# A change to a kernel

A Trainium2 kernel in raw Bass. Each change is traced through the code before it is run; then its result is given, and at the end why.

## The inputs

From the reference program:

~~~python
D_MODEL = 2048
BATCH = 1
SEQ = 256
DEPTH = 1
HEAD_DIM = 128
DIL_GROUPS = ((128, 1), (512, 4), (2048, 16))
HEADS_PER_DIL_GROUP = 4
N_HEADS_A = HEADS_PER_DIL_GROUP * len(DIL_GROUPS)
N_HEADS_B = 4
WIDTH_A = N_HEADS_A * HEAD_DIM
WIDTH_B = N_HEADS_B * HEAD_DIM
A_OUT = HEADS_PER_DIL_GROUP * HEAD_DIM
D_IN = 3 * WIDTH_A + 3 * WIDTH_B + 2 * D_MODEL
D_FF = 5632
CONV_WIDTH = 3
PLE_DIM = 256
BLOCK = 128
RMS_EPS = 1e-6
ALIBI_MAX = 8.0
N_Q_HEADS = 16
N_KV_HEADS = 2
HEAD_DIM_2 = 64
Q_PER_KV = N_Q_HEADS // N_KV_HEADS
WINDOW = 128
ATTN_WIDTH = N_Q_HEADS * HEAD_DIM_2
KV_WIDTH = N_KV_HEADS * HEAD_DIM_2
SSM_GROUP = 16
SSM_GROUPS = 32
SSM_WIDTH = SSM_GROUP * SSM_GROUPS
SSM_STATE = 64
DT_MIN = 0.001
DT_MAX = 0.1
IN_COLS = ATTN_WIDTH + 2 * KV_WIDTH + SSM_WIDTH + 2 * D_MODEL
NEG_BIG = -1e30
_drawn_inputs = setup_inputs
def setup_inputs(seed=0):
    out = dict(first_inputs(seed))
    for name, value in second_inputs(seed + 1).items():
        if name != "x":
            out[name + "_2"] = value
    return out
def setup_inputs(seed=0):
    import zlib
    import numpy as np
    out = dict(_drawn_inputs(seed))
    spreads = {}
    factors = {'conv_b': 6.741,
     'attn_norm_g_2': 8.0,
     'b_in_2': 8.0,
     'attn_sinks_2': 8.0,
     'ssm_a_re_2': 64.0,
     'ssm_a_im_2': 64.0,
     'ssm_log_dt_2': 64.0,
     'ssm_b_re_2': 64.0,
     'ssm_b_im_2': 64.0,
     'ssm_c_re_2': 64.0,
     'ssm_c_im_2': 64.0,
     'b_glu_2': 8.0,
     'ffn_norm_g_2': 5.733,
     'conv_b_2': 8.0,
     'final_norm_g_2': 7.775}
    for name, (base, spread) in spreads.items():
        noise = np.random.default_rng([zlib.crc32(name.encode()), seed]).standard_normal(out[name].shape)
        drawn = base * np.exp(spread * noise) if base else spread * noise
        out[name] = __import__('jax').numpy.asarray(drawn.astype(out[name].dtype))
    for name, factor in factors.items():
        out[name] = (out[name] * factor).astype(out[name].dtype)
    return out
~~~

## The kernel

This version passes the check below. Parts that the changes do not touch are left out, as marked.

~~~python
import math
from contextlib import ExitStack
import numpy as np
import concourse.bass as bass
from concourse import mybir
F32 = mybir.dt.float32
F32R = mybir.dt.float32r
I32 = mybir.dt.int32
ALU = mybir.AluOpType
ACT = mybir.ActivationFunctionType
AX = mybir.AxisListType
P = 128
TOK = 256
D = 2048
DT = D // P
FF = 5632
FT = FF // P
EPS = 1e-6
NEG = -1e30
PIECE_KT = 4
GROUP = 256
RING = 4
CROSSED = ((0, 0), (1, 0), (0, 1), (1, 1), (0, 2), (0, 3), (1, 2), (1, 3))
ACROSS = tuple((s, j) for j in range(4) for s in range(2))
DILATIONS = (1, 4, 16)
QA, KA, VA, QB, KB, VB, GATE_A, GATE_B = 0, 12, 24, 36, 40, 44, 48, 64
HEADS_A, HEADS_B = 12, 4
HEADS_2, KV_2, HD_2 = 16, 2, 64
Q2, K2, V2, U2, GATE_AT, GATE_SSM, PROJ2 = 0, 8, 9, 10, 14, 30, 46
STATE_TILES, STATE_BLOCK, STATE_RING = 16, 4, 4
ORDER_2 = [U2, U2 + 2, K2] + list(range(Q2, K2, 2)) + list(range(GATE_AT, PROJ2, 2))
LEAD = 4
at_unit = lambda u: 8 + 4 * u
at_stick = lambda h: 43 + 6 * h
at_state = lambda n: 8 + 4 * n
at_head = lambda h: 22 + 3 * h
def which(place, count, n):
    return [u for u in range(count) if place(u) == n]
BLK = 384
TAB = {"dist0": (0, BLK), "dist1": (BLK, BLK), "dist2": (2 * BLK, BLK), "penb": (3 * BLK, BLK),
       "distw": (4 * BLK, BLK),
       "tri": (5 * BLK, P), "ident": (5 * BLK + P, P), "ones": (5 * BLK + 2 * P, P)}
TAB_COLS = 5 * BLK + 3 * P
SIN, COS, NEG_SIN = 0, 1, 2
STATE_IM, STATE_RE = 0, 1
# ... lines 46 to 53 left out
PAR_COLS = _at
class Stage:
    def __init__(self, name, slots, bodies, x, x_ready, evac):
        self.name, self.slots, self.bodies = name, slots, bodies
        self.x, self.x_ready, self.evac = x, x_ready, evac
        self.crossed, self.spare, self.late, self.hi_first = (), None, {}, None
        self.written_out = 1
        self.halves = False
        self.pieces = [-(-kt // PIECE_KT) for _, _, kt, _ in slots]
        self.ppb = sum(self.pieces)
        assert self.ppb % RING == 0
    def walk(self, first):
        crossed = self.crossed if first else ()
        return list(crossed) + [(s, j) for s, n in enumerate(self.pieces) for j in range(n) if (s, j) not in crossed]
    def through(self, i, s):
        if isinstance(i, int) and i == 0:
            return max(n for n, (at, _) in enumerate(self.walk(True)) if at == s) + 1
        return i * self.ppb + sum(self.pieces[:s + 1])
# ... lines 72 to 74 left out
    owner, before, last = [], [], {}
    for st in stages:
        st.piece0, st.group0, st.evac0 = piece, group, done[st.evac]
# ... lines 78 to 86 left out
    for st in stages:
        st.owner, st.before = owner, before
    return piece, group
def build(nc, a, out):
    with ExitStack() as ctx:
        def sb(name, shape, dt=F32, scope=ctx):
            return scope.enter_context(nc.sbuf_tensor(name, shape, dt))
        def sem(name):
            return ctx.enter_context(nc.semaphore(name))
        hT = sb("hT", [P, DT, TOK])
        with ExitStack() as scope:
            m2T = sb("m2T", [P, DT, TOK], scope=scope)
        act_x = sb("act_x", [P, 2, DT, TOK], F32R)
        act_hi, act_lo = act_x[:, 0, :, :], act_x[:, 1, :, :]
        w_raw = sb("w_raw", [P, RING, PIECE_KT, GROUP])
        sb("before_w_hi", [P, 48])
        w_hi = sb("w_hi", [P, RING, PIECE_KT, GROUP], F32R)
        sb("before_w_lo", [P, 32])
        w_lo = sb("w_lo", [P, RING, PIECE_KT, GROUP], F32R)
        tab = sb("tab", [P, TAB_COLS])
        par = sb("par", [P, PAR_COLS])
        pT = sb("pT", [P, 2, TOK])
        rstd = sb("rstd", [P, TOK])
        small_c = sb("small_c", [P, 2])
        half_b = sb("half_b", [P, PROJ2 - GATE_AT])
        sinks = sb("sinks", [P, HEADS_2])
        ssm, ssm_i = sb("ssm", [P, 30, STATE_TILES]), sb("ssm_i", [P, STATE_TILES], I32)
        sb("before_stages", [P, 8])
        half_bias = lambda j: half_b[:, j:j + 1]
        eps, one = small_c[:, 0:1], small_c[:, 1:2]
        def table(name):
            at, n = TAB[name]
            return tab[:, at:at + n]
        def param(name, j):
            return par[:, PAR[name][0] + j:PAR[name][0] + j + 1]
        def param_at(name, j):
            return par[:, bass.ds(PAR[name][0] + j, 1)]
        ident, ones, tri = table("ident"), table("ones"), table("tri")
        def over(kept, *buffers):
            with ExitStack() as scope:
                if kept:
                    sb(f"skip{len(names)}", [P, kept], scope=scope)
                names.append(kept)
                return [sb(*b, scope=scope) for b in buffers]
        names = []
        T = TOK
# ... lines 133 to 145 left out
        f_x, gate_y, gate_g, val_y = over(
            0, ("f_x", [P, 2, FT, T], F32R), ("gate_y", [P, 2, T]), ("gate_g", [P, 2, T]), ("val_y", [P, 2, T]))
        f_hi, f_lo = f_x[:, 0, :, :], f_x[:, 1, :, :]
        p_x, = over(2 * FT * T, ("p_x", [P, 2, 2, T], F32R))
        p_hi, p_lo = p_x[:, 0, :, :], p_x[:, 1, :, :]
# ... lines 151 to 161 left out
        twin = [ctx.enter_context(nc.psum_tensor(f"twin{i}", [P, 2, 2, TOK], F32)) for i in range(2)]
        bank = [t[:, 0, :, :].rearrange("p h t -> p (h t)") for t in twin]
        ps_a = [t[:, 1, :, :].rearrange("p h t -> p (h t)") for t in twin]
        ps_t = [ctx.enter_context(nc.psum_tensor(f"ps_t{i}", [P, 512], F32)) for i in range(2)]
        ps_o = ctx.enter_context(nc.psum_tensor("ps_o", [P, 512], F32))
        ps_n = ctx.enter_context(nc.psum_tensor("ps_n", [P, 512], F32))
        x_landed = [sem(f"x_landed{i}") for i in range(4)]
        par_landed, tab_landed, p_landed = sem("par_landed"), sem("tab_landed"), sem("p_landed")
# ... lines 170 to 172 left out
        hi_ready, lo_ready = sem("hi_ready"), sem("lo_ready")
# ... lines 174 to 176 left out
        split_ready = sem("split_ready")
        f_ready = sem("f_ready")
# ... lines 179 to 202 left out
        def cols(w, kt, x0, step, at=0):
            return (a[w], lambda i: i * (step // G * P) + at // G * P, kt, x0)
        def main_x(first):
            return lambda j: (split_ready, first + j + 1)
        G = GROUP
        SPLIT = {}
        at = 0
# ... lines 210 to 221 left out
        st_mix = Stage("mix", tiles("w_in", range(QB, QB + 36, 2)), 1, act_x, None, "dve")
# ... lines 223 to 228 left out
        st_down = Stage("down", quad("w_down", FT), 2, f_x, lambda j: (f_ready, 2 * j + 2), "act")
# ... lines 230 to 243 left out
        for st in (st_up, st_gate, st_up2):
# ... lines 245 to 254 left out
        def bodies(eng, st, body):
            for i in range(st.written_out):
                body(i, i == 0)
            if st.bodies > st.written_out:
                with eng.Fori(st.written_out, st.bodies) as i:
                    body(i, False)
        def bank_of(st, i, s):
            if st.spare and isinstance(i, int) and i == 0 and s < 2:
                return st.spare[s]
            return bank[(st.group0 + s) % 2]
        def halves_of(st, s):
            of = twin[(st.group0 + s) % 2]
            return of[:, :, 0, :], of[:, :, 1, :]
        def with_epilogue(eng, st, piece, epilogue, beside=None, carried=None, carry_at=None, ahead=0, late=None):
# ... lines 269 to 286 left out
        def _(sp):
            sp.dma_start(par[:, 0:DT], a["params"][:, 0:DT]).then_inc(first_landed, 16)
            for st in stages:
                def states(n):
                    for m in which(lambda m: at_state(m) - 2 if m >= STATE_RING else 6 + m // 2, STATE_TILES, n):
                        if m >= STATE_RING:
                            sp.wait_ge(x_used, m - STATE_RING + 1)
                        else:
                            sp.wait_ge(ple_used, 8)
                        sp.dma_start(bc_pad[:, m % STATE_RING, :, :], a["bc_pad"][:, m, :, :]
                                     ).then_inc(bc_landed[m % STATE_RING], 16)
                def body(i, first, st=st):
                    at_row = [col(i) if isinstance(i, int) else sp.snap(col(i)) for _, col, _, _ in st.slots]
                    for at, (s, j) in enumerate(st.walk(first)):
                        w, _, kt, _ = st.slots[s]
                        q = st.piece0 + i * st.ppb + at
                        k = at % RING
                        n = min(PIECE_KT, kt - j * PIECE_KT)
                        if not (first and st.piece0 + at < RING):
                            sp.wait_ge(lo_ready, q - RING + 1)
                            sp.sem_inc(slots_freed, 1)
                        c0 = j * PIECE_KT * GROUP
                        sp.dma_start(w_raw[:, k, 0:n, :].rearrange("p k n -> p (k n)"),
                                     w[bass.ds(at_row[s], P), c0:c0 + n * GROUP]).then_inc(raw_landed[k], 16)
                        if st is st_in2:
                            states(at)
                        if st is st_in and first and 1 <= at < 4:
                            if at == 1:
                                sp.wait_ge(x_landed[0], 16)
                            sp.dma_start(hT[:, 4 * at:4 * at + 4, :], a["xT"][:, 4 * at:4 * at + 4, :]
                                         ).then_inc(x_landed[at], 16)
                        if st is st_in and first and at == 3:
                            sp.dma_start(par[:, DT:], a["params"][:, DT:]).then_inc(par_landed, 16)
                        if st is st_in and first and at == 5:
                            sp.dma_start(tab[:, :], a["tables"]).then_inc(tab_landed, 16)
                        if st is st_mix and at == 0:
                            sp.dma_start(pT[:, :, :], a["pT"]).then_inc(p_landed, 16)
                bodies(sp, st, body)
            for c in range(4):
                sp.wait_ge(split_ready, at + c + 1)
                sp.dma_start(out[:, 4 * c:4 * c + 4, :], hT[:, 4 * c:4 * c + 4, :]).then_inc(stored, 16)
            sp.wait_ge(stored, 64)
        @block.tensor
        def _(pe):
            def mm(o, l, r, start, stop):
                return pe.matmul(o, l, r, start=start, stop=stop, skip_group_check=True)
            def stream(st, beside=None):
                both, xh, xl = st.x, st.x[:, 0, :, :], st.x[:, 1, :, :]
                def body(i, first):
                    for at, (s, j) in enumerate(st.walk(first)):
                        _, _, kt, x0 = st.slots[s]
                        ps = bank_of(st, i, s)
                        if j == 0 and isinstance(i, int):
                            before = st.before[st.group0 + i * len(st.slots) + s]
                            if before is not None:
                                eng, n = st.owner[before]
                                pe.wait_ge(evacuated[eng], n)
                        elif j == 0:
                            pe.wait_ge(evacuated[st.evac], st.evac0 + i * len(st.slots) + s - 1)
                        q = st.piece0 + i * st.ppb + at
                        k = at % RING
                        n = min(PIECE_KT, kt - j * PIECE_KT)
                        if first and s == 0 and st.hi_first is not None:
                            pe.wait_ge(hi_ready, q + 1)
                            for t in range(n):
                                if t % 2 == 0:
                                    pe.wait_ge(x_hi_ready, st.hi_first + 2 * j + t // 2 + 1)
                                for c in range(2):
                                    mm(ps[:, c * TOK:(c + 1) * TOK], w_hi[:, k, t, c * P:(c + 1) * P],
                                       xh[:, x0 + j * PIECE_KT + t, :], j == 0 and t == 0 and c == 0, False)
                            pe.wait_ge(lo_ready, q + 1)
                            for t in range(n):
                                for c in range(2):
                                    mm(ps[:, c * TOK:(c + 1) * TOK], w_lo[:, k, t, c * P:(c + 1) * P],
                                       xh[:, x0 + j * PIECE_KT + t, :], False, False)
                            pe.wait_ge(*st.x_ready(j))
                            for t in range(n):
                                for c in range(2):
                                    last = mm(ps[:, c * TOK:(c + 1) * TOK], w_hi[:, k, t, c * P:(c + 1) * P],
                                              xl[:, x0 + j * PIECE_KT + t, :], False, j == st.pieces[s] - 1 and t == n - 1)
                            last.then_inc(piece_used, 1)
                            if beside:
                                beside(at)
                            continue
                        if first and s == 0 and st.x_ready:
                            pe.wait_ge(*st.x_ready(j))
                        pe.wait_ge(hi_ready, q + 1)
                        for t in range(n):
                            x = x0 + j * PIECE_KT + t
                            for c in range(2):
                                o = ps[:, c * TOK:(c + 1) * TOK]
                                w = w_hi[:, k, t, c * P:(c + 1) * P]
                                if st.halves:
                                    mm(twin[(st.group0 + s) % 2][:, c, :, :], w, both[:, :, x, :], j == 0 and t == 0, False)
                                    continue
                                mm(o, w, xh[:, x, :], j == 0 and t == 0 and c == 0, False)
                                mm(o, w, xl[:, x, :], False, False)
                        pe.wait_ge(lo_ready, q + 1)
                        for t in range(n):
                            x = x0 + j * PIECE_KT + t
                            for c in range(2):
                                o = halves_of(st, s)[0][:, c, :] if st.halves else ps[:, c * TOK:(c + 1) * TOK]
                                last = mm(o, w_lo[:, k, t, c * P:(c + 1) * P],
                                          xh[:, x, :], False, j == st.pieces[s] - 1 and t == n - 1)
                        last.then_inc(piece_used, 1)
                        if isinstance(i, int) and beside:
                            beside(i * st.ppb + at)
                bodies(pe, st, body)
            def sum_squares(n):
                if n == 0:
                    pe.wait_ge(tab_landed, 16)
                if n == 2:
                    pe.wait_ge(quarters_added, 1)
                    mm(ps_n[:, 0:TOK], ones, eT[:, 0, :], True, False)
                    mm(ps_n[:, 0:TOK], ones, eT[:, 1, :], False, True).then_inc(sum_ready, 1)
# ... lines 402 to 408 left out
            def sums_beside(n):
                return lambda piece: sum_squares(n) if piece == {0: 7, 2: 9, 5: 3}[n] else None
            def turn_values(n):
                tile = (VA + 2 * n) if n < HEADS_A // 2 else VB + 2 * n - HEADS_A
                if n >= 2:
                    pe.wait_ge(v_kept, n - 1)
                for t in range(4):
                    last = pe.transpose(ps_t[n % 2][:, t * P:(t + 1) * P],
                                        proj1[:, tile + t // 2, (t % 2) * P:(t % 2) * P + P], ident)
                last.then_inc(v_turned, 1)
            def mixer_1(n):
                if n == 4:
                    pe.wait_ge(evacuated["dve"], st_mix.evac0)
                if n in (4, 5, 6):
                    turn_values(2 * n - 8)
# ... lines 424 to 539 left out
            stream(st_up, sums_beside(2))
            stream(st_down)
            stream(st_ple, lambda piece: sum_squares(3) if piece == 0 else None)
            stream(st_gate)
# ... lines 544 to 550 left out
            stream(st_down2)
            sum_squares(6)
        @block.scalar
        def _(act):
            def hi(st):
                def piece(i, j, s):
                    q = st.piece0 + i * st.ppb + j
                    k = j % RING
                    n = min(PIECE_KT, st.slots[s][2])
                    act.wait_ge(raw_landed[k], 16 * (st.piece0 // RING + j // RING + 1) + i * (16 * st.ppb // RING))
                    if not (isinstance(i, int) and q < RING):
                        act.wait_ge(piece_used, q - RING + 1)
                    act.activation(w_hi[:, k, 0:n, :], w_raw[:, k, 0:n, :], ACT.Copy).then_inc(hi_ready, 1)
                return piece
            def ahead(st, pieces):
                for at in pieces:
                    hi(st)(0, at, st.walk(True)[at][0])
            def stream(st, epilogue=None, beside=None, carried=None, carry_at=None, ahead=0, late=None):
                return with_epilogue(act, st, hi(st), epilogue, beside, carried, carry_at, ahead, late)
            def whole(st, i, s):
                act.wait_ge(piece_used, st.piece0 + st.through(i, s))
            def square(n, j, k, src):
                if not (n == 0 and isinstance(j, int) and j < 2):
                    act.wait_ge(sq_used, 8 * pooled(n) + j - 1)
                act.activation(sq_slot(n, k), src, ACT.Square).then_inc(sq_ready, 1)
            def copy_to(st, dst, norm=None):
                def ep(i, s):
                    whole(st, i, s)
                    pair = i * len(st.slots) + s
                    ps = bank_of(st, i, s)[:, :].rearrange("p (c t) -> p c t", c=2)
                    if norm is not None:
                        square(norm, pair, s % 2, ps)
                    act.activation(dst[:, bass.ds(2 * pair, 2), :], ps, ACT.Copy).then_inc(evacuated["act"], 1)
                return ep
            def square_residual(st, n, done, done0):
                def ep(i, s):
                    pair = i * len(st.slots) + s
                    act.wait_ge(done, done0 + pair + 1)
                    square(n, pair, s % 2, hT[:, bass.ds(2 * pair, 2), :])
                return ep
            def root(n):
                act.wait_ge(sum_ready, n + 1)
                act.activation(rstd[:, :], ps_n[:, 0:TOK], ACT.Sqrt, bias=eps[:, 0:1],
                               scale=1.0 / D).then_inc(std_ready, 1)
            def round_up(n, c):
# ... lines 596 to 605 left out
                elif n:
                    act.wait_ge(piece_used, (st_down if n == 3 else st).piece0)
                if gain is None:
                    act.activation(act_hi[:, 4 * c:4 * c + 4, :], hT[:, 4 * c:4 * c + 4, :], ACT.Copy).then_inc(x_hi_ready, 2)
                    return
                for t in range(4 * c, 4 * c + 4):
# ... lines 612 to 616 left out
            def norm_beside(n):
                def beside(piece):
                    if piece < 4:
                        round_up(n, piece)
                    if n == 2 and piece < 4 or n == 0 and 4 <= piece < 8:
                        for j in (2 * (piece % 4), 2 * (piece % 4) + 1):
                            square(n, j, j % 2, hT[:, 2 * j:2 * j + 2, :])
                    if piece == (7 if n else 11):
                        root(n)
                return beside
            def open_gates(st):
                def ep(i, s):
                    n = (st.group0 - st_mix.group0) + i * len(st.slots) + s
                    if st is st_mix and s < 6:
                        return
                    act.wait_ge(evacuated["dve"], st_mix.evac0 + n + 1)
                    x = proj1[:, bass.ds(QB + 2 * n, 2), :]
                    act.activation(x, x, ACT.Tanh, scale=0.5).then_inc(gates_open, 1)
                return ep
            def add_bias(st):
                def ep(i, s):
                    tile = ORDER_2[{st_in2: 0, st_in2b: 20, st_in2c: 21}[st] + s]
                    gate = tile >= GATE_AT
                    act.wait_ge(evacuated["dve"], st.evac0 + s + 1)
                    for c in range(2):
                        x = proj2[:, tile + c, :]
                        if gate:
                            last = act.activation(x, x, ACT.Tanh, scale=0.5, bias=half_bias(tile + c - GATE_AT))
                        else:
                            last = act.activation(x, x, ACT.Identity, bias=param("b_in_2", tile + c))
                    last.then_inc(biased_ready, 1)
                return ep
            def mixer_1(n):
                scale = 1.0 / math.sqrt(P)
                for p in which(lambda p: LEAD + 4 + p // 2 if p < 6 else at_stick(0) + LEAD - 1, 8, n):
                    tile = (VA + 2 * p) if p < HEADS_A // 2 else VB + 2 * p - HEADS_A
                    act.wait_ge(v_turned, p + 1)
                    act.activation(proj1[:, tile:tile + 2, :], ps_t[p % 2][:, :].rearrange("p (c t) -> p c t", c=2),
                                   ACT.Copy).then_inc(v_kept, 1)
                for u in which(lambda u: at_unit(u) + LEAD + 1, 8, n):
                    k = 3 * P * (u % 2 + 1)
# ... lines 658 to 666 left out
                for u in which(lambda u: at_unit(u) + LEAD + 5, 8, n):
                    k = 3 * P * (u % 2 + 1)
                    act.wait_ge(p_turned, u + 1)
                    if k > 512:
                        act.activation(pT_buf[:, 512:k], ps_t[1][:, 0:k - 512], ACT.Copy)
                    act.activation(pT_buf[:, 0:min(k, 512)], ps_t[0][:, 0:min(k, 512)], ACT.Copy).then_inc(pt_kept, 1)
                for u in which(lambda u: at_unit(u) + LEAD + 7, 8, n):
                    act.wait_ge(o_ready, u + 1)
                    act.activation(proj1[:, QA + u // 2, (u % 2) * P:(u % 2) * P + P], ps_o[:, 0:P],
                                   ACT.Copy).then_inc(o_kept, 1)
                for h in which(lambda h: at_stick(h) + LEAD + 6, HEADS_B, n):
                    act.wait_ge(ob_ready, h + 1)
                    act.activation(proj1[:, QB + h, :], ps_o[:, 0:TOK], ACT.Copy).then_inc(ob_kept, 1)
                for h in which(lambda h: at_stick(h) + LEAD + 1, HEADS_B, n):
                    act.wait_ge(zb_abs, h + 1)
# ... lines 682 to 687 left out
            def mixer_2(n, last_ple):
# ... lines 689 to 697 left out
                for m in which(lambda m: at_state(m) + LEAD - 1, STATE_TILES, n):
# ... lines 699 to 712 left out
                    act.activation(cz_t[:, m % 2, 0, :], c_im, ACT.Copy, scale=col(6))
                    act.activation(cz_t[:, m % 2, 1, :], c_im, ACT.Copy, scale=col(5)).then_inc(out_scaled, 1)
                for h in which(lambda h: at_head(h) + LEAD + 1, HEADS_2, n):
                    act.wait_ge(s_max, 8 + h + 1)
# ... lines 717 to 723 left out
                for h in which(lambda h: at_head(h) + LEAD + 6, HEADS_2, n):
                    act.wait_ge(p_turned, 8 + h + 1)
                    act.activation(pT2_buf, ps_t[1][:, 0:BLK], ACT.Copy).then_inc(pt_kept, 1)
                for h in which(lambda h: at_head(h) + LEAD + 3, HEADS_2, n):
                    b, o = s2_buf[:, h % 2, :], 16 * (h % 2)
                    act.wait_ge(recip_ready, 8 + h + 1)
                    act.activation(b[:, 0:P], b[:, 0:P], ACT.Copy, scale=small2[:, o + 10:o + 11])
                    act.activation(b[:, P:BLK], b[:, P:BLK], ACT.Copy, scale=small2[:, o + 11:o + 12]).then_inc(p_norm, 1)
                for h in which(lambda h: at_head(h) + LEAD + 8, HEADS_2, n):
                    if h % 2:
                        act.wait_ge(o_ready, 8 + h // 2 + 1)
                        act.activation(proj2[:, Q2 + h // 2, :], ps_n[:, 0:TOK], ACT.Copy).then_inc(o_kept, 1)
            def gelu_gate(st, base, func):
                def ep(i, s):
                    if st.halves:
                        whole(st, i, s)
                        if not (isinstance(i, int) and base + i == 0):
                            act.wait_ge(f_ready if s else gate_act, base + i)
                        act.activation((val_y if s else gate_y)[:, :, :], halves_of(st, s)[1], ACT.Copy
                                       ).then_inc(half_kept, 1)
# ... lines 744 to 746 left out
                    if not (isinstance(i, int) and base + i == 0):
                        act.wait_ge(f_ready, base + i)
                    act.activation(gate_g[:, :, :], gate_y[:, :, :], func).then_inc(gate_act, 1)
                return ep
# ... lines 751 to 766 left out
            def beside_up(piece):
                if piece in (5, 7):
                    round_up(2, (piece - 1) // 2)
                if piece in (7, 8):
                    for c in (2 * piece - 14, 2 * piece - 13):
                        x = slice(4 * c, 4 * c + 4)
                        act.activation(eT[:, x, :], hT[:, x, :], ACT.Square).then_inc(quarter_squared, 1)
                if piece == 13:
                    root(2)
# ... lines 776 to 788 left out
            def ple(i, s):
                whole(st_gate, i, s)
                n = i * 2 + s
                if not (isinstance(i, int) and n == 0):
                    act.wait_ge(ple_used, n)
                act.activation(sg[:, :, :], bank_of(st_gate, i, s)[:, :].rearrange("p (c t) -> p c t", c=2),
                               ACT.Sigmoid).then_inc(evacuated["act"], 1)
                if s or not isinstance(i, int) or i:
                    square(4, n - 1, (s - 1) % 2, hT[:, bass.ds(2 * n - 2, 2), :])
# ... lines 798 to 801 left out
            def last_bias():
                bias(0, 18)
                bias(0, 19)
# ... lines 805 to 808 left out
            def glu(i, s):
                whole(st_glu, i, s)
                dst, func = (glu_v, ACT.Identity) if s < 2 else (glu_g, ACT.Sigmoid)
                for c in range(2):
                    last = act.activation(dst[:, 2 * (s % 2) + c, :],
                                          bank_of(st_glu, i, s)[:, c * TOK:(c + 1) * TOK],
                                          func, bias=param("b_glu_2", 2 * s + c))
                last.then_inc(evacuated["act"], 1)
# ... lines 817 to 821 left out
            last = stream(st_down2, square_residual(st_down2, 6, evacuated["dve"], st_down2.evac0), None, last)
            act.preload_act_table(ACT.Sqrt)
            last()
            root(6)
        @block.vector
        def _(dve):
            def lo(st):
                def piece(i, j, s):
                    q = st.piece0 + i * st.ppb + j
                    k = j % RING
                    n = min(PIECE_KT, st.slots[s][2])
                    dve.wait_ge(hi_ready, q + 1)
                    dve.tensor_tensor(w_lo[:, k, 0:n, :], w_raw[:, k, 0:n, :], w_hi[:, k, 0:n, :].bitcast(F32),
                                      ALU.subtract).then_inc(lo_ready, 1)
                return piece
            def ahead(st, pieces):
                for at in pieces:
                    lo(st)(0, at, st.walk(True)[at][0])
            def stream(st, epilogue=None, beside=None, carried=None, carry_at=None, ahead=0):
                return with_epilogue(dve, st, lo(st), epilogue, beside, carried, carry_at, ahead)
            def whole(st, i, s):
                dve.wait_ge(piece_used, st.piece0 + st.through(i, s))
            def split(src, hi, lo):
                dve.tensor_copy(hi, src)
                dve.drain()
                return dve.tensor_tensor(lo, src, hi.bitcast(F32), ALU.subtract)
            def root(n):
                dve.wait_ge(std_ready, n + 1)
                dve.reciprocal(rstd[:, :], rstd[:, :])
                dve.drain()
            over_tokens = rstd[:, :].unsqueeze(1).to_broadcast([P, 2, TOK])
            def round_off(n, c):
                dve.wait_ge(x_hi_ready, {0: 0, 2: 8, 3: 16, 4: 24, 5: 32}[n] + 2 * c + 2)
                gain = {0: "g_mix_pre", 2: "g_ffn_pre", 3: None, 4: "attn_norm_g_2", 5: "ffn_norm_g_2"}[n]
                if gain is None:
                    x = slice(4 * c, 4 * c + 4)
                    dve.tensor_tensor(act_lo[:, x, :], hT[:, x, :], act_hi[:, x, :].bitcast(F32),
                                      ALU.subtract).then_inc(split_ready, 1)
                    return
                for t in range(4 * c, 4 * c + 4):
                    last = dve.scalar_tensor_tensor(out=act_lo[:, t, :], in0=hT[:, t, :], scalar=param(gain, t),
                                                    in1=act_hi[:, t, :].bitcast(F32), op0=ALU.mult, op1=ALU.subtract)
                last.then_inc(split_ready, 1)
            def round_off_beside(n, ahead=None):
                def beside(piece):
                    if piece < 3:
                        if ahead and piece < 2:
                            ahead(piece + 2)
                        round_off(n, piece + 1)
                    if piece == 7 and n != 3:
                        root(n)
                return beside
            def normed(src, n, c, parts=1):
                k = 4 // parts
                over = rstd[:, :].unsqueeze(1).to_broadcast([P, k, TOK])
                for at in range(0, 4, k):
                    x, t = slice(4 * c + at, 4 * c + at + k), tmp[:, c % 2, at:at + k, :]
                    dve.wait_ge(gained, 8 * n + 2 * c + (at + k) // 2)
                    dve.tensor_tensor(t, src[:, x, :], over, ALU.mult)
                    dve.drain()
                    dve.tensor_tensor(hT[:, x, :], hT[:, x, :], t, ALU.add).then_inc(resid_ready, k // 2)
            def scaled_to(st, dst, pair0=0):
                def ep(i, s):
                    whole(st, i, s)
                    t = (pair0 + i * len(st.slots) + s) * 2
                    dve.tensor_tensor(dst[:, bass.ds(t, 2), :],
                                      bank_of(st, i, s)[:, :].rearrange("p (c t) -> p c t", c=2),
                                      over_tokens, ALU.mult).then_inc(evacuated["dve"], 1)
                return ep
# ... lines 891 to 928 left out
            MAG, ZR, ZI, NZR, NZI, POW = 1, 5, 6, 7, 8, 14
# ... lines 930 to 934 left out
                def ts(o, x, s1, s2, op0, op1=None):
                    dve.tensor_scalar(o, x, s1, s2, op0, op1) if op1 is not None else dve.tensor_scalar(o, x, s1, None, op0)
                    dve.drain()
                def tt(o, x, y, op):
                    dve.tensor_tensor(o, x, y, op)
                    dve.drain()
                def stt(o, x, s, y, op0, op1):
                    dve.scalar_tensor_tensor(out=o, in0=x, scalar=s, in1=y, op0=op0, op1=op1)
                    dve.drain()
# ... lines 944 to 1120 left out
            def gated_sum(st, proj, gate0, gate1, open_gate, opened):
                n_pair = len(st.slots) // 2
                def ep(i, s):
# ... lines 1124 to 1132 left out
                    if s % 2:
# ... lines 1134 to 1141 left out
                        if s % 4 == 3:
                            last.then_inc(split_ready, 1)
                return ep
            def conv(dst, ps, w, b, tile, half_tiles):
                for c in range(2):
                    x, y = ps[:, c, :], dst[:, c, :]
                    dve.tensor_scalar(y, x, param_at(w, 2 * half_tiles + tile + c), param_at(b, tile + c), ALU.mult, ALU.add)
                for back in (1, 2):
                    dve.drain()
                    for c in range(2):
                        x, y = ps[:, c, 0:TOK - back], dst[:, c, back:]
                        last = dve.scalar_tensor_tensor(out=y, in0=x, scalar=param_at(w, (2 - back) * half_tiles + tile + c),
                                                        in1=y, op0=ALU.mult, op1=ALU.add)
                return last
            def scaled_pairs(st, at):
                def ep(i, s):
                    whole(st, i, s)
                    t = ORDER_2[at + s]
                    dve.tensor_tensor(proj2[:, t:t + 2, :], bank_of(st, i, s)[:, :].rearrange("p (c t) -> p c t", c=2),
                                      over_tokens, ALU.mult).then_inc(evacuated["dve"], 1)
                return ep
            def ffn(st, base, w, b, tiles, value_conv):
                def ep(i, s):
                    whole(st, i, s)
                    if st.halves:
                        pair, y = halves_of(st, s)[0], (val_y if s else gate_y)
                        dve.wait_ge(half_kept, st.half0 + 2 * i + s + 1)
                        dve.tensor_tensor(pair, pair, y[:, :, :], ALU.add)
                        dve.drain()
                    else:
                        pair = bank_of(st, i, s)[:, :].rearrange("p (c t) -> p c t", c=2)
                    if s == 0 or value_conv:
                        dve.tensor_tensor(pair, pair, over_tokens, ALU.mult)
                        dve.drain()
                    if s == 0:
                        conv(gate_y, pair, w, b, 2 * i, tiles).then_inc(evacuated["dve"], 1)
                        return
                    if value_conv:
                        conv(val_y, pair, w, b, 2 * i + FT, tiles).then_inc(evacuated["dve"], 1)
                        dve.drain()
                        dve.wait_ge(gate_act, base + i + 1)
                        dve.tensor_tensor(val_y[:, :, :], val_y[:, :, :], gate_g[:, :, :], ALU.mult)
                    else:
                        dve.tensor_tensor(val_y[:, :, :], pair, over_tokens, ALU.mult).then_inc(evacuated["dve"], 1)
                        dve.drain()
                        dve.wait_ge(gate_act, base + i + 1)
                        dve.tensor_tensor(val_y[:, :, :], val_y[:, :, :], gate_g[:, :, :], ALU.mult)
                    dve.drain()
                    split(val_y[:, :, :], f_hi[:, bass.ds(2 * i, 2), :], f_lo[:, bass.ds(2 * i, 2), :]).then_inc(f_ready, 1)
                return ep
            def add_to_residual(st):
                def ep(i, s):
                    whole(st, i, s)
                    h = hT[:, bass.ds((i * len(st.slots) + s) * 2, 2), :]
                    dve.tensor_tensor(h, h, bank_of(st, i, s)[:, :].rearrange("p (c t) -> p c t", c=2),
                                      ALU.add).then_inc(evacuated["dve"], 1)
                return ep
            def ple(i, s):
                n = i * 2 + s
                dve.wait_ge(evacuated["act"], st_gate.evac0 + n + 1)
                h = hT[:, bass.ds(2 * n, 2), :]
                dve.tensor_tensor(sg[:, :, :], sg[:, :, :], eT[:, bass.ds(2 * n, 2), :], ALU.mult)
                dve.drain()
                dve.tensor_tensor(h, h, sg[:, :, :], ALU.add).then_inc(ple_used, 1)
# ... lines 1206 to 1210 left out
            def beside_in(piece):
                if 1 <= piece < 4:
                    round_off(0, piece)
                if piece == 11:
                    root(0)
# ... lines 1216 to 1222 left out
            dve.wait_ge(ob_kept, HEADS_B)
            split(proj1[:, QA:QA + 4, :], y_hi[:, 0:4, :], y_lo[:, 0:4, :]).then_inc(split_ready, 1)
            split(proj1[:, QB:QB + 4, :], y_hi[:, 4:8, :], y_lo[:, 4:8, :]).then_inc(split_ready, 1)
            last = stream(st_rest, scaled_to(st_rest, proj1, QB // 2 + 18), None, last)
            last = stream(st_branch, gated_sum(st_branch, proj1, GATE_A, GATE_B, gates_open, 16), None, last)
# ... lines 1228 to 1245 left out
                    dve.wait_ge(quarter_squared, c + 2)
                    dve.tensor_tensor(eT[:, 4 * c:4 * c + 4, :], eT[:, 4 * c:4 * c + 4, :],
                                      eT[:, 4 * c + 4:4 * c + 8, :], ALU.add)
                    dve.drain()
                if piece == 9:
                    dve.tensor_tensor(eT[:, 0:4, :], eT[:, 0:4, :], eT[:, 8:12, :], ALU.add)
                    dve.drain()
                    dve.tensor_tensor(eT[:, 0:2, :], eT[:, 0:2, :], eT[:, 2:4, :], ALU.add).then_inc(quarters_added, 1)
                if piece == 13:
                    root(2)
            last = stream(st_up, ffn(st_up, 0, "conv_w", "conv_b", 2 * FT, True), beside_up, ahead=4)
            def beside_down(n):
                if n == 4:
                    dve.wait_ge(p_landed, 16)
                    dve.drain()
                    split(pT[:, :, :], p_hi[:, :, :], p_lo[:, :, :]).then_inc(split_ready, 1)
                if n in (8, 16, 24, 32):
                    discretize(n // 8 - 1)
            last = stream(st_down, None, beside_down, last)
            def fed(c):
                normed(m2T, 1, c)
            def beside_ple(piece):
                if piece == 4:
                    root(3)
                if piece == 6:
                    fed(0)
            stream(st_ple, None, beside_ple)
            ahead(st_gate, (0,))
            round_off(3, 0)
            def beside_gate(piece):
                if piece == 0:
                    fed(1)
                if piece == 1:
                    round_off(3, 1)
                if piece == 2:
                    fed(2)
                if piece == 3:
                    round_off(3, 2)
                    fed(3)
                if piece == 5:
                    round_off(3, 3)
# ... lines 1287 to 1289 left out
            dve.wait_ge(y_act, 1)
            split(proj2[:, U2:U2 + 4, :], x2_hi[:, 8:12, :], x2_lo[:, 8:12, :]).then_inc(split_ready, 1)
            def beside_glu(piece):
                if piece in (1, 3):
                    c = piece // 2
                    if c == 0:
                        dve.wait_ge(o_kept, 16)
                    split(proj2[:, Q2 + 4 * c:Q2 + 4 * c + 4, :], x2_hi[:, 4 * c:4 * c + 4, :],
                          x2_lo[:, 4 * c:4 * c + 4, :]).then_inc(split_ready, 1)
            stream(st_glu, None, beside_glu, last)
            def gate_glu(piece):
                if piece == 2:
                    dve.wait_ge(evacuated["act"], st_glu.evac0 + 4)
                    dve.tensor_tensor(glu_v[:, :, :], glu_v[:, :, :], glu_g[:, :, :], ALU.mult)
                    dve.drain()
                    split(glu_v[:, :, :], x2_hi[:, 12:16, :], x2_lo[:, 12:16, :]).then_inc(split_ready, 1)
            last = stream(st_in2c, scaled_pairs(st_in2c, 21), gate_glu)
            last = stream(st_branch2, gated_sum(st_branch2, proj2, GATE_AT, GATE_SSM, biased_ready, 23), None, last)
            last_out = stream(st_out2, add_to_residual(st_out2), None, last, 0)
            def up_beside(piece):
                if piece < 4:
                    round_off(5, piece)
                if piece == 2:
                    last_out()
                    dve.drain()
                if piece == 7:
                    root(5)
# ... lines 1317 to 1320 left out
            for c in range(4):
                for t in range(4):
                    h = hT[:, 4 * c + t, :]
                    last = dve.scalar_tensor_tensor(out=h, in0=h, scalar=param("final_norm_g_2", 4 * c + t),
                                                    in1=rstd[:, :], op0=ALU.mult, op1=ALU.mult)
                last.then_inc(split_ready, 1)
        @block.gpsimd
        def _(pool):
# ... lines 1329 to 1342 left out
            def rotations(n):
                both = [P, 2, 16, 16]
                fine_sin, fine_cos = (turns[:, i, 0, n, :].unsqueeze(1).unsqueeze(1).to_broadcast(both) for i in (SIN, COS))
                coarse = turns[:, :, 1, n, :].unsqueeze(3).to_broadcast(both)
                sin_cos, t = rot[:, n % 2, SIN:COS + 1, :], turn_t[:, :, :]
                pool.drain()
                pool.tensor_tensor(sin_cos.rearrange("p i (a b) -> p i a b", b=16), coarse, fine_cos, ALU.mult)
                pool.tensor_tensor(t.rearrange("p i (a b) -> p i a b", b=16), coarse, fine_sin, ALU.mult)
                pool.drain()
                s, c = rot[:, n % 2, SIN, :], rot[:, n % 2, COS, :]
                pool.tensor_tensor(c, c, t[:, SIN, :], ALU.subtract)
                pool.tensor_tensor(s, s, t[:, COS, :], ALU.add).then_inc(rot_ready, 1)
# ... lines 1355 to 1367 left out
            def add_gained(n, src, gain, st):
                def scale(j):
                    pool.wait_ge(evacuated["act"], st.evac0 + j + 1)
                    for t in (2 * j, 2 * j + 1):
                        last = pool.tensor_scalar(src[:, t, :], src[:, t, :], param(gain, t), None, ALU.mult)
                    last.then_inc(gained, 1)
                add_squares(n, scale)
# ... lines 1375 to 1393 left out
    def put(name, v):
        at, n = TAB[name]
        t[:, at:at + n] = v
# ... lines 1397 to 1408 left out
    def put(name, x, rows=1):
        at, n = PAR[name]
        t[:, at:at + n] = np.asarray(x).reshape(rows * n // rows, P).T
# ... lines 1412 to 1420 left out
def padded(v):
    bc = np.zeros((P, STATE_TILES, 4, P), np.float32)
    for i, part in enumerate(("re", "im")):
        vb, vc = np.asarray(v[f"ssm_b_{part}_2"])[0], np.asarray(v[f"ssm_c_{part}_2"])[0]
        for g in range(32):
            ch, st = slice(16 * (g % 8), 16 * (g % 8) + 16), slice(64 * (g % 2), 64 * (g % 2) + 64)
            bc[ch, g // 2, i, st] = vb[g].T
            bc[st, g // 2, 2 + i, ch] = vc[g].T
    return bc
def grouped(w):
    rows, n = w.shape
    return np.ascontiguousarray(w.reshape(rows // P, P, n // GROUP, GROUP).transpose(2, 1, 0, 3)).reshape(
        n // GROUP * P, rows // P * GROUP)
WEIGHTS = ["w_in", "w_branch_a", "w_branch_b", "w_out", "w_up", "w_down", "w_ple_in", "w_ple_gate",
           "w_in_2", "w_glu_2", "w_branch_attn_2", "w_branch_ssm_2", "w_out_2", "w_up_2", "w_down_2"]
def kernel(**inputs):
    import concourse.bacc as bacc
    from concourse.bass_utils import run_bass_kernel_spmd
    def turned(x, tiles):
        return np.ascontiguousarray(np.asarray(x).reshape(TOK, tiles, P).transpose(2, 1, 0))
# ... lines 1441 to 1445 left out
    a = {k: nc.dram_tensor(f"in_{k}", v.shape, mybir.dt.from_np(v.dtype), kind="ExternalInput").ap()
         for k, v in arrays.items()}
    out = nc.dram_tensor("out_T", (P, DT, TOK), F32, kind="ExternalOutput").ap()
# ... lines 1449 to 1453 left out
~~~

## The check

Each version is built for the chip and then run in the instruction-level simulator with its race detector on. The run must end, and the outputs must be finite and agree with the reference within bounds. A version can fail by a data race, a semaphore race, a deadlock, NaN or inf, wrong values, a read of memory that it has not written, or a refusal by the build. The simulator fills memory that was never written with NaN and refuses most reads of bytes that still belong to an earlier tile.

## Change 1, to the kernel above

~~~diff
--- before.py
+++ after.py
@@ -20,6 +20,9 @@
 PIECE_KT = 4
 GROUP = 256
 RING = 4
+ROW = GROUP + 16
+SLOT = PIECE_KT * ROW + 4
+HI_OFF, LO_OFF, STAGE_OFF = (0, 0, 0)
 CROSSED = ((0, 0), (1, 0), (0, 1), (1, 1), (0, 2), (0, 3), (1, 2), (1, 3))
 ACROSS = tuple((s, j) for j in range(4) for s in range(2))
 DILATIONS = (1, 4, 16)
@@ -99,19 +102,23 @@
         act_x = sb("act_x", [P, 2, DT, TOK], F32R)
         act_hi, act_lo = act_x[:, 0, :, :], act_x[:, 1, :, :]
         w_raw = sb("w_raw", [P, RING, PIECE_KT, GROUP])
-        sb("before_w_hi", [P, 48])
-        w_hi = sb("w_hi", [P, RING, PIECE_KT, GROUP], F32R)
-        sb("before_w_lo", [P, 32])
-        w_lo = sb("w_lo", [P, RING, PIECE_KT, GROUP], F32R)
+        if HI_OFF:
+            sb("before_w_hi", [P, HI_OFF])
+        w_hi_ring = sb("w_hi", [P, RING * SLOT], F32R)
+        if LO_OFF:
+            sb("before_w_lo", [P, LO_OFF])
+        w_lo_ring = sb("w_lo", [P, RING * SLOT], F32R)
+        w_hi, w_lo = ([ring[:, k * SLOT:k * SLOT + PIECE_KT * ROW].rearrange("p (t g) -> p t g", g=ROW) for k in range(RING)]
+                      for ring in (w_hi_ring, w_lo_ring))
         tab = sb("tab", [P, TAB_COLS])
         par = sb("par", [P, PAR_COLS])
-        pT = sb("pT", [P, 2, TOK])
         rstd = sb("rstd", [P, TOK])
         small_c = sb("small_c", [P, 2])
         half_b = sb("half_b", [P, PROJ2 - GATE_AT])
         sinks = sb("sinks", [P, HEADS_2])
         ssm, ssm_i = sb("ssm", [P, 30, STATE_TILES]), sb("ssm_i", [P, STATE_TILES], I32)
-        sb("before_stages", [P, 8])
+        if STAGE_OFF:
+            sb("before_stages", [P, STAGE_OFF])
         half_bias = lambda j: half_b[:, j:j + 1]
         eps, one = small_c[:, 0:1], small_c[:, 1:2]
         def table(name):
@@ -319,8 +326,9 @@
                             sp.dma_start(par[:, DT:], a["params"][:, DT:]).then_inc(par_landed, 16)
                         if st is st_in and first and at == 5:
                             sp.dma_start(tab[:, :], a["tables"]).then_inc(tab_landed, 16)
-                        if st is st_mix and at == 0:
-                            sp.dma_start(pT[:, :, :], a["pT"]).then_inc(p_landed, 16)
+                        if st is st_down and isinstance(i, int) and at == 0:
+                            sp.wait_ge(f_ready, 22)
+                            sp.dma_start(val_y[:, :, :], a["pT"]).then_inc(p_landed, 16)
                 bodies(sp, st, body)
             for c in range(4):
                 sp.wait_ge(split_ready, at + c + 1)
@@ -352,17 +360,17 @@
                                 if t % 2 == 0:
                                     pe.wait_ge(x_hi_ready, st.hi_first + 2 * j + t // 2 + 1)
                                 for c in range(2):
-                                    mm(ps[:, c * TOK:(c + 1) * TOK], w_hi[:, k, t, c * P:(c + 1) * P],
+                                    mm(ps[:, c * TOK:(c + 1) * TOK], w_hi[k][:, t, c * P:(c + 1) * P],
                                        xh[:, x0 + j * PIECE_KT + t, :], j == 0 and t == 0 and c == 0, False)
                             pe.wait_ge(lo_ready, q + 1)
                             for t in range(n):
                                 for c in range(2):
-                                    mm(ps[:, c * TOK:(c + 1) * TOK], w_lo[:, k, t, c * P:(c + 1) * P],
+                                    mm(ps[:, c * TOK:(c + 1) * TOK], w_lo[k][:, t, c * P:(c + 1) * P],
                                        xh[:, x0 + j * PIECE_KT + t, :], False, False)
                             pe.wait_ge(*st.x_ready(j))
                             for t in range(n):
                                 for c in range(2):
-                                    last = mm(ps[:, c * TOK:(c + 1) * TOK], w_hi[:, k, t, c * P:(c + 1) * P],
+                                    last = mm(ps[:, c * TOK:(c + 1) * TOK], w_hi[k][:, t, c * P:(c + 1) * P],
                                               xl[:, x0 + j * PIECE_KT + t, :], False, j == st.pieces[s] - 1 and t == n - 1)
                             last.then_inc(piece_used, 1)
                             if beside:
@@ -375,7 +383,7 @@
                             x = x0 + j * PIECE_KT + t
                             for c in range(2):
                                 o = ps[:, c * TOK:(c + 1) * TOK]
-                                w = w_hi[:, k, t, c * P:(c + 1) * P]
+                                w = w_hi[k][:, t, c * P:(c + 1) * P]
                                 if st.halves:
                                     mm(twin[(st.group0 + s) % 2][:, c, :, :], w, both[:, :, x, :], j == 0 and t == 0, False)
                                     continue
@@ -386,7 +394,7 @@
                             x = x0 + j * PIECE_KT + t
                             for c in range(2):
                                 o = halves_of(st, s)[0][:, c, :] if st.halves else ps[:, c * TOK:(c + 1) * TOK]
-                                last = mm(o, w_lo[:, k, t, c * P:(c + 1) * P],
+                                last = mm(o, w_lo[k][:, t, c * P:(c + 1) * P],
                                           xh[:, x, :], False, j == st.pieces[s] - 1 and t == n - 1)
                         last.then_inc(piece_used, 1)
                         if isinstance(i, int) and beside:
@@ -560,7 +568,7 @@
                     act.wait_ge(raw_landed[k], 16 * (st.piece0 // RING + j // RING + 1) + i * (16 * st.ppb // RING))
                     if not (isinstance(i, int) and q < RING):
                         act.wait_ge(piece_used, q - RING + 1)
-                    act.activation(w_hi[:, k, 0:n, :], w_raw[:, k, 0:n, :], ACT.Copy).then_inc(hi_ready, 1)
+                    act.activation(w_hi[k][:, 0:n, 0:GROUP], w_raw[:, k, 0:n, :], ACT.Copy).then_inc(hi_ready, 1)
                 return piece
             def ahead(st, pieces):
                 for at in pieces:
@@ -831,7 +839,7 @@
                     k = j % RING
                     n = min(PIECE_KT, st.slots[s][2])
                     dve.wait_ge(hi_ready, q + 1)
-                    dve.tensor_tensor(w_lo[:, k, 0:n, :], w_raw[:, k, 0:n, :], w_hi[:, k, 0:n, :].bitcast(F32),
+                    dve.tensor_tensor(w_lo[k][:, 0:n, 0:GROUP], w_raw[:, k, 0:n, :], w_hi[k][:, 0:n, 0:GROUP].bitcast(F32),
                                       ALU.subtract).then_inc(lo_ready, 1)
                 return piece
             def ahead(st, pieces):
@@ -1258,7 +1266,7 @@
                 if n == 4:
                     dve.wait_ge(p_landed, 16)
                     dve.drain()
-                    split(pT[:, :, :], p_hi[:, :, :], p_lo[:, :, :]).then_inc(split_ready, 1)
+                    split(val_y[:, :, :], p_hi[:, :, :], p_lo[:, :, :]).then_inc(split_ready, 1)
                 if n in (8, 16, 24, 32):
                     discretize(n // 8 - 1)
             last = stream(st_down, None, beside_down, last)
~~~

### Trace

1. Hunks in order.
- Constants: `ROW` = 272, `SLOT` = 4*272+4 = 1092, and all three offsets are 0.
- Allocation: `w_hi` and `w_lo` become lists of four views into flat rings of 4368 words. The three pads and `pT` go.
- SP: the `pT` load leaves `st_mix`. It now writes `val_y` at piece 0 of `st_down`, after `sp.wait_ge(f_ready, 22)`.
- PE: five operands become `w_hi[k][:, t, ...]` or `w_lo[k][:, t, ...]`.
- ACT: the `hi` output becomes `w_hi[k][:, 0:n, 0:GROUP]`.
- DVE: `lo` uses the same views.
- DVE: `split` in `beside_down(4)` reads `val_y` instead of `pT`.

2. Space. Each ring grows from 4096 to 4368 words, so the two grow by 544. The pads give back 48+32+8 = 88 and `pT` gives back 512. The net is -56 words, or -224 bytes per partition. The offsets are 0, so no zero-width tensor is allocated. The space total shrinks.

3. Ring views. Slot k covers words 1092k to 1092k+1087. For k=0 this is 0..1087, for k=1 it is 1092..2179, and for k=3 it is 3276..4363, inside 4368. Each view holds 4 rows of 272. Producers fill columns 0:256, and PE reads `c*P:(c+1)*P`, at most column 255. The unwritten 16 columns and 4 trailing words are never read. In `hi`, `lo` and PE the list index is the Python remainder of a piece number within the body. Every stage has `self.ppb % RING == 0`, so the slots keep their phase.

4. Operand rules. The later dimensions step 272 words and 1 word inside one partition, and dim 0 still supplies the partitions. All starts are multiples of 4 bytes, which meets the element alignment in the Trainium skill's "SBUF — State Buffer". ACT still writes F32R, DVE still bitcasts the hi values to F32, and PE reads F32R in SBUF. The ring's `piece_used`, `hi_ready` and `lo_ready` waits are unchanged.

5. Does `val_y` overlap the split's outputs? `f_x` takes 2*FT*T words, followed by `gate_y` (2T), `gate_g` (2T) and `val_y` (2T). `p_x` starts after 2*FT*T and takes 4T words, so `p_hi` lies on `gate_y` and `p_lo` on `gate_g`. `val_y` begins exactly at the end of `p_x`, so the split does not overwrite its source. The DMA shape [P,2,256] matches the old destination.

6. Can the DMA overwrite `val_y` too early? The last `ffn` epilogue of `st_up` (i=21, s=1) multiplies into `val_y`, drains, and ends with `split(val_y[:, :, :], ...).then_inc(f_ready, 1)`. The base is 0 and there are 44/2 = 22 bodies, so value 22 is this final split. The increment sits on the subtraction, the last reader, after the copy and a drain. The WAR hazard is closed by that count. The DMA's full 16 on `p_landed` then precedes the DVE read.

7. Who permits value 22? The epilogue is carried: `last = stream(st_up, ffn(...), beside_up, ahead=4)`, then `last = stream(st_down, None, beside_down, last)`. The 22nd increment is therefore issued by DVE inside the `st_down` stream. ACT's last GELU work, which DVE awaits through `gate_act`, belongs to the corresponding ACT stream, whose call is not printed.

8. What has SP issued when it waits? At `st_down` i=0, at=0 it issues the weight DMA for q = piece0, and the next lines are the new wait and the `val_y` load. Pieces 1, 2 and 3 come from later trips of the same loop. SP is one instruction stream, so while `f_ready` is 21 none of them is issued. Before the change SP could issue pieces 1 to 3 as `lo_ready` for earlier pieces arrived, with no tie to `f_ready`.

9. At which piece does DVE run the carried epilogue? The placing lines in `with_epilogue` are left out. The printed facts bound it. The default is `carry_at=None`, while `st_out2` alone among the printed DVE calls passes 0 explicitly: `stream(st_out2, add_to_residual(st_out2), None, last, 0)`. An explicit 0 points to a default other than piece 0. The upper bound is `beside_down(4)`, whose split writes over `gate_y` and `gate_g`, both needed by the carried epilogue. The default is then probably one of pieces 1 to 4.

10. Trip with the carry after piece 1. DVE does `lo` for piece 0, then `lo` for piece 1, which needs `hi_ready >= piece0+2`. ACT's `hi` for piece 1 needs `raw_landed[1]` for a DMA that SP has not issued. SP waits for `f_ready` 22, and DVE would produce it only after piece 1. The cycle is DVE → ACT → SP → DVE. A carry after piece 2 or 3 closes the same cycle at piece 1. Only a carry reached before DVE or ACT asks for piece 1 escapes. PE cannot break it, because it increments neither `raw_landed` nor `f_ready`.

11. Could `ahead` rescue it? The printed `st_down` call on DVE gives no `ahead`, and preparing pieces 1 to 3 would need their raw data as well. `st_up`'s `ahead=4` concerns `st_up`'s own first pieces. No printed line supplies `st_down` piece 1 without SP.

12. Remaining places. SP's condition is `isinstance(i, int) and at == 0`; `written_out` is 1 by default, and a stage-specific setting may be among the left-out lines. `st_down` has 4 slots of 11 pieces, so `beside_down(4)` comes well before `st_ple`, and the 16 on `p_landed` would suffice. `f_ready` has no other printed increment before `st_up2`. Reuse of `val_y` there follows the earlier split on DVE by several stages.

13. Weighing. The strided ring, the space, the aliasing of `val_y` and the count 22 all close. The new SP wait sits ahead of the DMAs for `st_down` pieces 1 to 3, while its producer is an epilogue carried into that stage. The explicit `carry_at` of 0 elsewhere suggests this epilogue runs after piece 1 or later, which would stop every engine on any schedule. The unseen placement leaves some chance of a pass. The forecast is a deadlock at the start of `st_down`.

Verdict before the run: it deadlocks (chance of passing: 36 in 100).

### Result

The version deadlocked.

~~~text
DeadlockException: Deadlock detected!
simulate(): machine quiescent with 47 timeline(s) still parked — deadlock:
  core 0 I-17066: parked on SemWait { wait: SyncWait { sync_type: semaphore, id: 110, ant_name: Some("raw_landed1"), wait_mode: sem_ge_imm, wait_value: Some(1552), wait_reg: None }, receive_overhead_ns: 4 }
  core 0 I-19923: parked on SemWait { wait: SyncWait { sync_type: semaphore, id: 114, ant_name: Some("hi_ready"), wait_mode: sem_ge_imm, wait_value: Some(386), wait_reg: None }, receive_overhead_ns: 7 }
  core 0 I-21986: parked on SemWait { wait: SyncWait { sync_type: semaphore, id: 126, ant_name: Some("sq_ready"), wait_mode: sem_ge_imm, wait_value: Some(17), wait_reg: None }, receive_overhead_ns: 35 }
  core 0 I-6675: parked on SemWait { wait: SyncWait { sync_type: semaphore, id: 114, ant_name: Some("hi_ready"), wait_mode: sem_ge_imm, wait_value: Some(386), wait_reg: None }, receive_overhead_ns: 29 }
[cut]
~~~

## Trying a fix

Step 10 found it. With `piece0` 384, piece 1 is 385: `raw_landed1` 1552 is ACT's 16*97, and `hi_ready` 386 fits DVE's `lo` and PE. The printed part, cut before SP's wait, leaves `sq_ready` 17 unplaced. SP needs pieces 1 to 3 issued before its `f_ready` wait.

~~~diff
--- before.py
+++ after.py
@@ -327,5 +327,5 @@
                         if st is st_in and first and at == 5:
                             sp.dma_start(tab[:, :], a["tables"]).then_inc(tab_landed, 16)
-                        if st is st_down and isinstance(i, int) and at == 0:
+                        if st is st_down and first and at == 7:
                             sp.wait_ge(f_ready, 22)
                             sp.dma_start(val_y[:, :, :], a["pT"]).then_inc(p_landed, 16)
~~~

At 7, SP has issued pieces 0 to 7 before it waits for `f_ready` 22. Reaching that point needs `lo_ready` 388, for pieces 0 to 3, which DVE supplies before `beside_down(4)` waits on `p_landed`. The carried epilogue likely precedes that split, since the split overwrites `gate_y` and `gate_g`. Using `first` keeps one load. No space or count changes. The main risk is a left-out user of `val_y`'s bytes, or a fault in the strided rings that the deadlock hid. Chance of passing: 87 in 100.

The patched version passed the check.

The run confirms that with the wait at `at == 7` every engine ends and the outputs agree; the patched version was not run on a chip. The patch cures the fault and keeps the wait for the 22nd `f_ready` before the write to `val_y`. The forecast's order, the carried epilogue before the split, was a guess at left-out lines of `with_epilogue`; the pass bears it out, since DVE waits on `p_landed` before that split and SP starts the load only after the 22nd `f_ready`. It does not fix the piece. The strided rings were not tested alone.

## Why change 1 failed

The deciding rule comes from the code: one in-order SP stream must not wait for work that needs its own later DMAs. Before the change the `pT` load stood in `st_mix` with a destination of its own and no `f_ready` wait, so SP ran on into the pieces of `st_down`. A chip would hang too, since the semaphore cycle is in the program itself.

The trace in hindsight. The forecast was right, by the right cause. Steps 8 to 10 decided it, and they hold.

Step 9 guessed the carry position from the explicit 0 given to `st_out2`, since `with_epilogue` is partly left out. The deadlock shows that `lo` of piece 1 comes before DVE can supply the 22nd `f_ready`. The patched version shows that eight issued pieces are enough, with the split still at `n == 4`. Neither run fixes the exact piece.

Step 12 left `written_out` of `st_down` open. The `first` in the patched version limits the load to one body, but the result does not show whether more bodies are written out.

To carry over. When a load moves behind a new semaphore wait in an in-order DMA-issuing stream, check whether the awaited increment comes from work, such as a carried epilogue, that first needs DMAs this same stream issues later. Count how many pieces must be issued before that wait. Then check that none of those issues waits for work that comes after the load's own consumer.
